# A change to a kernel

A Trainium2 kernel in Tile. Each change is traced through the code before it is run; then its result is given, and at the end why.

## The inputs

From the reference program:

~~~python
D_MODEL = 1024
BATCH = 1
SEQ = 256
DEPTH = 2
GRID_W = 64
CTX_LEN = 256
N_HEADS = 8
N_KV_HEADS = 2
HEAD_DIM = 128
Q_PER_KV = N_HEADS // N_KV_HEADS
ROPE_THETA = 10000.0
Q_BLOCK = 128
GLA_HEADS = 4
GLA_DK = D_MODEL // 2 // GLA_HEADS
GLA_DV = D_MODEL // GLA_HEADS
GLA_RANK = 16
GLA_TAU = 16.0
GLA_CHUNK = 64
CONV_CH = D_MODEL
CONV_WIDTH = 31
D_FF = -(-8 * D_MODEL // (3 * 256)) * 256
ALPHA = (2.0 * DEPTH) ** 0.25
BETA = (8.0 * DEPTH) ** -0.25
NORM_EPS = 1e-6
ATT_Q = N_HEADS * HEAD_DIM
ATT_KV = N_KV_HEADS * HEAD_DIM
GLA_K = GLA_HEADS * GLA_DK
GLA_V = GLA_HEADS * GLA_DV
N_BRANCH = 3
MEM_SPLITS = (ATT_KV, ATT_KV, GLA_K, GLA_V, 2 * GLA_RANK)
REST_SPLITS = (ATT_Q, GLA_K, GLA_V, 2 * CONV_CH, N_BRANCH * D_MODEL)
MEM_COLS = sum(MEM_SPLITS)
IN_COLS = MEM_COLS + sum(REST_SPLITS)
kernel_name = 'hybrid_gla_conformer_gqa_diffusion_trunk'
_drawn_inputs = setup_inputs
def setup_inputs(seed: int = 0) -> dict:
    key = jax.random.key(seed)
    ks = jax.random.split(key, 27)
    def nrm(i, shape, scale):
        return jax.random.normal(ks[i], shape, jnp.float32) * scale
    D = D_MODEL
    L = DEPTH
    return {
        'x': nrm(0, (BATCH, SEQ, D), 1.0),
        'c': nrm(1, (BATCH, D), 1.0),
        'ctx': nrm(2, (BATCH, CTX_LEN, D), 1.0),
        'c_ctx': nrm(3, (D,), 1.0),
        'w_ada': nrm(4, (L, D, 6 * D), 0.3 * D ** -0.5),
        'b_ada': nrm(5, (L, 6 * D), 0.02),
        'w_in': nrm(6, (L, D, IN_COLS), D ** -0.5),
        'q_norm': 1.0 + nrm(7, (L, HEAD_DIM), 0.02),
        'k_norm': 1.0 + nrm(8, (L, HEAD_DIM), 0.02),
        'w_att_o': nrm(9, (L, ATT_Q, D), ATT_Q ** -0.5),
        'gla_w_a2': nrm(10, (L, 2, GLA_RANK, GLA_K), GLA_RANK ** -0.5),
        'gla_b_a': nrm(11, (L, 2, GLA_K), 0.5),
        'gla_norm': 1.0 + nrm(12, (L, GLA_DV), 0.02),
        'w_gla_o': nrm(13, (L, GLA_V, D), GLA_V ** -0.5),
        'conv_w_dw': nrm(14, (L, CONV_WIDTH, 1, CONV_CH), CONV_WIDTH ** -0.5),
        'conv_b_dw': nrm(15, (L, CONV_CH), 0.02),
        'conv_ln_g': 1.0 + nrm(16, (L, CONV_CH), 0.02),
        'conv_ln_b': nrm(17, (L, CONV_CH), 0.02),
        'w_conv_o': nrm(18, (L, CONV_CH, D), CONV_CH ** -0.5),
        'w_out': nrm(19, (L, D, D), BETA * D ** -0.5),
        'ln1_g': 1.0 + nrm(20, (L, D), 0.02),
        'ln1_b': nrm(21, (L, D), 0.02),
        'w_ff_gate': nrm(22, (L, D, D_FF), D ** -0.5),
        'w_ff_up': nrm(23, (L, D, D_FF), D ** -0.5),
        'w_ff_down': nrm(24, (L, D_FF, D), BETA * D_FF ** -0.5),
        'ln2_g': 1.0 + nrm(25, (L, D), 0.02),
        'ln2_b': nrm(26, (L, D), 0.02),
    }
def setup_inputs(seed=0):
    import zlib
    import numpy as np
    out = dict(_drawn_inputs(seed))
    spreads = {}
    factors = {'ctx': 8.0,
     'c_ctx': 8.0,
     'b_ada': 6.691,
     'q_norm': 8.0,
     'k_norm': 8.0,
     'w_att_o': 7.242,
     'gla_w_a2': 8.0,
     'gla_b_a': 8.0,
     'gla_norm': 28.108,
     'conv_b_dw': 8.0,
     'conv_ln_g': 29.324,
     'conv_ln_b': 28.357}
    for name, (base, spread) in spreads.items():
        noise = np.random.default_rng([zlib.crc32(name.encode()), seed]).standard_normal(out[name].shape)
        drawn = base * np.exp(spread * noise) if base else spread * noise
        out[name] = jnp.asarray(drawn.astype(out[name].dtype))
    for name, factor in factors.items():
        out[name] = (out[name] * factor).astype(out[name].dtype)
    return out
~~~

## The kernel

This version passes the check below. Parts that the changes do not touch are left out, as marked.

~~~python
import math
import numpy as np
import concourse.bacc as bacc
import concourse.bass as bass
import concourse.tile as tile
from concourse import mybir
from concourse.bass_utils import run_bass_kernel_spmd
from concourse.masks import make_identity
F32 = mybir.dt.float32
F32R = mybir.dt.float32r
U8 = mybir.dt.uint8
BF16 = mybir.dt.bfloat16
AF = mybir.ActivationFunctionType
ALU = mybir.AluOpType
AX = mybir.AxisListType
DEPTH = 2
D = 1024
KC = 8
NH = 8
HD = 128
GH = 4
CW = 31
DFF = 2816
FC = DFF // 128
ALPHA = (2.0 * DEPTH) ** 0.25
EPS = 1e-6
QSCALE = 128 ** -0.5
CONV_LAG = (2500, 2500)
EVAC = 800
LATE = 40
NX_GLU, NX_FF = 2, 3
LEVELS = (1, 2, 4, 8, 16, 32, 64)
OFF = {1: 0, 2: 256, 4: 384, 8: 448, 16: 480, 32: 496, 64: 504, 128: 508}
NSUM = 510
FM_KG, FM_QG, FM_R, FM_GA, FM_GG, FM_GATE = 0, 4, 8, 16, 24, 32
C_TAP, C_CB, C_CG, C_CBETA, C_BA, C_GN, C_QN, C_KN, C_M1, C_M2, NCOL = 0, 248, 256, 264, 272, 280, 282, 283, 284, 285, 286
def cap(t, off, dims):
    a = t[:]
    return bass.AP(tensor=a.tensor, offset=a.offset + off, ap=[list(a.ap[0])] + [list(d) for d in dims])
def win(y, sel, off):
    return cap(y, sel.start * 271 + off, [[271, sel.stop - sel.start], [1, 256]])
class Trunk:
    BUFS = dict(hl=32, y=8, qt=8, kv=2, g=6, raw=5, whi=3, wlo=2, t4=4, tA=2, tB=4, pt=2, S=3, h1=3, sm=10, sa=8, sg=6, st=4,
                mc=4, cacc=1, jk=1)
    def __init__(self, nc, tc, I, O, pool, psum, cpool):
        self.nc, self.tc, self.I, self.O = nc, tc, I, O
        self.pool, self.psum, self.cpool = pool, psum, cpool
        self.n = 0
        self.fenced = self.lastmm = None
        self.bg = []
        self.ahead = 30
    def nm(self, s):
        self.n += 1
        return f"{s}_{self.n}"
    def T(self, tag, shape, dt=F32, name=None):
        return self.pool.tile(shape, dt, tag=tag, bufs=self.BUFS[tag], name=self.nm(name or tag))
    def pair(self, tag="hl"):
        return self.T(tag, [128, 512], F32R, name="hi"), self.T(tag, [128, 512], F32R, name="lo")
    def PS(self, tag, shape=(128, 512)):
        return self.psum.tile(list(shape), F32, tag=tag, bufs=dict(mm=4, tr=2, sd=2)[tag], name=self.nm(tag))
    def step(self, n=1):
        for _ in range(n):
            for g in self.bg[:2]:
                try:
                    next(g)
                except StopIteration:
                    self.bg.remove(g)
    def rstd(self, out, in_, mul, add, n, tag="sm"):
        nc = self.nc
        t = self.T(tag, [128, 4])
        if mul is None:
            nc.gpsimd.tensor_scalar(out=t[:, :n], in0=in_, scalar1=add, scalar2=None, op0=ALU.add)
        else:
            nc.gpsimd.tensor_scalar(out=t[:, :n], in0=in_, scalar1=mul, scalar2=add, op0=ALU.mult, op1=ALU.add)
        nc.gpsimd.tensor_tensor(out=out, in0=t[:, :n], in1=self.mhalf.to_broadcast([128, n]), op=ALU.pow)
    def split(self, hi, lo, src, eng=None):
        nc = self.nc
        nc.scalar.activation(out=hi, in_=src, func=AF.Copy)
        (eng or nc.vector).tensor_tensor(out=lo, in0=src, in1=hi.bitcast(F32), op=ALU.subtract)
    def wload(self, src, n=1024):
        nc, tc = self.nc, self.tc
        with tc.high_priority(offset=self.ahead):
            raw = self.T("raw", [128, 1024])
            nc.sync.dma_start(out=raw[:, :n], in_=src)
            hi = self.T("whi", [128, 1024], F32R)
            lo = self.T("wlo", [128, 1024], F32R)
            self.split(hi[:, :n], lo[:, :n], raw[:, :n])
        return hi, lo
    def wload_hl(self, src):
        nc = self.nc
        with self.tc.high_priority(offset=self.ahead):
            raw = self.T("raw", [128, 1024])
            nc.sync.dma_start(out=raw, in_=src)
            his, los = [], []
            for kk in range(2):
                hi, lo = self.pair()
                self.split(hi, lo, raw[:, kk * 512:(kk + 1) * 512])
                his.append(hi)
                los.append(lo)
        return his, los
    def evac(self):
        return self.tc.high_priority(offset=EVAC)
    def after(self, i, name):
        self.tc.add_manual_dep(i.ins, name, mybir.DependencyInfo(
            mybir.DependencyClass.NoSync, mybir.DependencyReason.DATA), reason="order")
    def mm(self, *a, **k):
        i = self.nc.tensor.matmul(*a, **k)
        if self.fenced is not None:
            self.after(i, self.fenced)
            self.fenced = None
        self.lastmm = i.ins.name
    def fence(self):
        self.fenced = self.lastmm
    def mm3(self, ps, w, xs, first, last):
        (wh, wl), (xh, xl) = w, xs
        mm = self.mm
        mm(ps, wh, xh, start=first, stop=False)
        mm(ps, wh, xl, start=False, stop=False)
        mm(ps, wl, xh, start=False, stop=last)
    def fm(self, src, ps, mov, m=128):
        hi, lo = self.wload(src, KC * m)
        for k in range(KC):
            s = slice(k * m, (k + 1) * m)
            self.mm3(ps, (hi[:, s], lo[:, s]), mov[k], k == 0, k == KC - 1)
    def tm(self, srcs, stat, tiles, tail, done, pre=None, ncol=512, deep=False):
        pss = [self.PS("mm") for _ in tiles]
        nk = 2 * len(srcs)
        mm = self.mm
        def part(i, t, j, hi, lo):
            o = pss[i][:, :ncol]
            for kk in range(2):
                k = 2 * j + kk
                s = slice(kk * ncol, (kk + 1) * ncol)
                wh, wl = (hi[kk], lo[kk]) if deep and j >= len(srcs) - tail else (hi[:, s], lo[:, s])
                xh, xl = stat(t, k)
                mm(o, xh, wh, start=(k == 0), stop=False)
                mm(o, xh, wl, start=False, stop=False)
                mm(o, xl, wh, start=False, stop=(k == nk - 1))
        for j in range(len(srcs) - tail):
            if pre:
                pre(j)
# ... lines 142 to 145 left out
        ws = []
        for j in range(len(srcs) - tail, len(srcs)):
            if pre:
                pre(j)
            ws.append(self.wload_hl(srcs[j]) if deep else self.wload(srcs[j], 2 * ncol))
        for i, t in enumerate(tiles):
            for j, (hi, lo) in enumerate(ws):
                part(i, t, len(srcs) - tail + j, hi, lo)
            done(i, t, pss[i])
            if i < tail:
                self.step()
    def consts(self):
        nc, I, cp = self.nc, self.I, self.cpool
        def C(name, shape, dt=F32):
            return cp.tile(shape, dt, name=name)
        self.xin = []
        self.ident = C("ident", [128, 128])
        make_identity(nc, self.ident)
        self.mhalf = C("mhalf", [128, 1])
        nc.vector.memset(self.mhalf, -0.5)
        self.onecol = C("onecol", [128, 1])
        nc.vector.memset(self.onecol, 1.0 / D)
        self.onesD = C("onesD", [128, 128])
        nc.vector.memset(self.onesD, 1.0 / D)
        self.sel = C("sel", [128, 2])
        for g in range(2):
            nc.vector.tensor_reduce(out=self.sel[:, g:g + 1], in_=self.ident[:, 16 * g:128:32], op=ALU.add, axis=AX.X)
        self.sc = C("sc", [128, KC, 32])
        self.masks = C("masks", [128, len(LEVELS), 128], U8)
    def load_consts(self):
        nc, I = self.nc, self.I
        mf = self.T("t4", [128, len(LEVELS), 128], name="mf")
        nc.sync.dma_start(out=mf, in_=I["masks"])
        nc.vector.tensor_copy(self.masks, mf)
    def layer_consts(self, l):
        nc, I = self.nc, self.I
        cols = self.cpool.tile([128, NCOL], F32, tag="cols", bufs=1, name=self.nm("cols"))
        nc.sync.dma_start(out=cols, in_=I["cols"][l])
        for a, n in ((C_TAP, 8 * CW), (C_CG, 16), (C_GN, 2)):
            nc.vector.tensor_scalar(out=cols[:, a:a + n], in0=cols[:, a:a + n], scalar1=0.5, scalar2=None,
                                    op0=ALU.mult)
        self.col = cols
        qk = self.T("h1", [128, 2, 128], name="qk")
        nc.sync.dma_start(out=qk, in_=I["qknorm"][l].unsqueeze(0).to_broadcast([128, 2, 128]))
        cs = self.T("t4", [128, 2, 2, 128], name="cs")
        nc.sync.dma_start(out=cs, in_=I["cossin"])
        rope = self.T("t4", [128, 2, 2, 2, 128], name="rope")
        self.rope = [rope[:, i] for i in range(2)]
        for w in range(2):
            for t in range(2):
                nc.gpsimd.tensor_tensor(out=self.rope[w][:, t], in0=cs[:, t],
                                        in1=qk[:, w:w + 1, :].to_broadcast([128, 2, 128]), op=ALU.mult)
    def silu_c(self):
        nc = self.nc
        c = self.T("tB", [128, KC, 32])
        nc.sync.dma_start(out=c, in_=self.I["cc"])
        t = self.T("tB", [128, KC, 32])
        nc.scalar.activation(out=t, in_=c, func=AF.Tanh, scale=0.5)
        nc.vector.tensor_scalar(out=t, in0=t, scalar1=0.5, scalar2=0.5, op0=ALU.mult, op1=ALU.add)
        nc.vector.tensor_tensor(out=self.sc, in0=t, in1=c, op=ALU.mult)
    def ada_head(self, l, res):
        nc, I = self.nc, self.I
        b = self.T("mc", [128, 2, 2, KC], name="b0")
        nc.sync.dma_start(out=b, in_=I["b0"][l])
        nc.vector.tensor_scalar(out=b[:, :, 1, :], in0=b[:, :, 1, :], scalar1=1.0, scalar2=None, op0=ALU.add)
        mc = self.T("mc", [128, 32], name="modcol")
        res[(l, 0)] = mc
        for j in range(4):
            ps = self.PS("sd")
            for i in range(4):
                if l == 0 and j % 2:
                    raw = [self.T("qt", [128, 512], name="ada") for _ in range(2)]
                    for kk in range(2):
                        nc.sync.dma_start(out=raw[kk], in_=I["w_ada0"][l, j, i][:, kk * 512:(kk + 1) * 512])
                else:
                    raw = self.T("raw" if l else "t4", [128, 1024], name="ada")
                    nc.sync.dma_start(out=raw, in_=I["w_ada0"][l, j, i])
                    raw = [raw[:, :512], raw[:, 512:]]
                for kk in range(2):
                    k = 2 * i + kk
                    g = k % 4
                    nc.tensor.matmul(ps[32 * g:32 * g + 32, :], self.sc[:, k, :], raw[kk],
                                     start=(k < 4), stop=(k >= 4))
                yield
            m = self.T("cacc", [128, 512], name="m")
            nc.vector.tensor_copy(m, ps)
            tr = self.PS("tr", (128, 8))
            for t in range(4):
                nc.tensor.matmul(tr[:, 2 * t:2 * t + 2], m[:, t * 128:(t + 1) * 128], self.sel, start=True, stop=True)
            nc.vector.tensor_tensor(out=mc.rearrange("p (s h k) -> p s h k", s=2, h=2)[:, :, :, 2 * j:2 * j + 2],
                                    in0=tr.rearrange("p (h t s) -> p s h t", h=2, t=2),
                                    in1=b[:, :, :, 2 * j:2 * j + 2], op=ALU.add)
            yield
    def ada_gen(self, l, r, res):
        nc, I = self.nc, self.I
        ps = self.PS("mm")
        for k in range(KC):
            for hf in range(2):
# ... lines 244 to 258 left out
        mc = self.T("mc", [128, 32], name="modcol")
# ... lines 260 to 273 left out
    def stats(self, st):
        nc = self.nc
        mv = self.T("sm", [128, 2])
        nc.vector.bn_aggr(out=mv, in_=st)
        rs = self.T("sm", [128, 1])
        self.rstd(rs, mv[:, 1:2], None, EPS, 1)
        return mv, rs
# ... lines 281 to 320 left out
    def roped(self, x, c, tab, n, eng):
        eng.tensor_tensor(out=c, in0=x, in1=tab[:, 0:1, :].to_broadcast([128, n, 128]), op=ALU.mult)
        eng.tensor_tensor(out=x, in0=x, in1=tab[:, 1:2, :].to_broadcast([128, n, 128]), op=ALU.mult)
        sw = x.rearrange("p n (i two) -> p n i two", two=2)
        cw = c.rearrange("p n (i two) -> p n i two", two=2)
        eng.tensor_tensor(out=cw, in0=cw, in1=sw[:, :, :, ::-1], op=ALU.add)
    def q_proc(self, t, n, ps, rope):
        nc = self.nc
        ss = self.T("sm", [128, 4])
        sc = self.cpool.tile([128, 4], F32, tag="qsc", bufs=16, name=self.nm("qsc"))
# ... lines 331 to 348 left out
    def attend(self, st, n, oa, ntok):
# ... lines 350 to 353 left out
        P = {}
# ... lines 355 to 371 left out
        def values(hh, tt):
            h = 4 * n + hh
            t = 2 * st + tt
            p = P.pop((hh, tt))
            tr = self.PS("tr", (128, 4, 128))
            for c in range(nkc):
                nc.tensor.transpose(tr[:, c, :], p[:, c * 128:(c + 1) * 128], self.ident)
            pt = self.T("pt", [128, 4, 128], name="pt")
            nc.scalar.activation(out=pt[:, :nkc], in_=tr[:, :nkc, :], func=AF.Copy)
            po = self.PS("sd", (128, 128))
            for c in range(nkc):
                nc.tensor.matmul(po, self.v[:, ko // 128 + c, n * 128:(n + 1) * 128],
                                 pt[:, c, :], start=(c == 0), stop=(c == nkc - 1))
            cpg = 512 // ntok
            hi, lo = oa[h // cpg]
            a = (h % cpg) * 256 + t * 128
# ... lines 388 to 396 left out
    def gla_prep(self, h):
        nc = self.nc
        ea = [self.T("tB", [128, 512], name="ea") for _ in range(2)]
        sums = [self.T("t4", [128, 2, NSUM], name="sums") for _ in range(2)]
        w = self.T("h1", [128, 2, 128], name="w2raw")
        nc.sync.dma_start(out=w[:, 0, :], in_=self.I["w2"][self.l, h])
        nc.scalar.activation(out=w[:, 1, :].bitcast(F32R), in_=w[:, 0, :], func=AF.Copy)
        w2 = self.T("S", [128, 256], F32R, name="w2")
        nc.vector.scalar_tensor_tensor(out=w2[:, :128], in0=w[:, 1, :], scalar=self.col[:, C_M1:C_M1 + 1],
                                       in1=w[:, 0, :], op0=ALU.mult, op1=ALU.add)
        for d in range(2):
            ps = self.PS("sd")
            nc.tensor.matmul(ps, w2[64 * d:64 * d + 64, :128], self.glrT[64 * d:64 * d + 64, :], start=True, stop=True)
            b = self.col[:, C_BA + d * 4 + h:C_BA + d * 4 + h + 1]
            nc.scalar.activation(out=ea[d], in_=ps, func=AF.Abs, bias=b)
# ... lines 412 to 414 left out
        for d in range(2):
            nc.scalar.activation(out=ea[d], in_=ea[d], func=AF.Exp, scale=-1.0)
        for d in range(2):
            nc.scalar.activation(out=ea[d], in_=ea[d], func=AF.Ln, bias=1.0)
        for s in (1, 0):
            for d in range(2):
                g = sums[s][:, d, 0:256]
                nc.vector.tensor_tensor(out=g, in0=g, in1=ea[d][:, s * 256:(s + 1) * 256], op=ALU.subtract)
            for lev in LEVELS:
                a, n = OFF[lev], 256 // lev
                nc.vector.tensor_tensor(out=sums[s][:, :, a + n:a + n + n // 2], in0=sums[s][:, :, a:a + n:2],
                                        in1=sums[s][:, :, a + 1:a + n:2], op=ALU.add)
            nc.scalar.activation(out=sums[s], in_=sums[s], func=AF.Exp, scale=1.0 / 16)
        return sums
    def gla_head(self, h, kq, vg, og, last, me):
        nc = self.nc
        W = 256
        E = self.gla_prep(h)
        yield
        while self.bg[0] is not me[0]:
            yield
        X, at = {}, {}
        order = (1, 0)
        for s in order:
            X[s] = self.T("kv", [128, 4, W], name="X")
            nc.scalar.activation(out=cap(X[s], W, [[2 * W, 2], [1, W]]),
                                 in_=kq[s][:, 0:1, :].to_broadcast([128, 2, W]), func=AF.Copy)
            if last and s == 1:
                continue
            nc.vector.tensor_tensor(out=cap(X[s], 2 * W, [[-2 * W, 2], [1, W]]), in0=E[s][:, :, 0:W],
                                    in1=kq[s][:, 1:2, :].to_broadcast([128, 2, W]), op=ALU.mult)
            at[s] = self.T("h1", [128, 2, 128], name="at")
            ps = self.PS("sd", (128, 2, 128))
            for c in range(2):
                a = slice(c * 128, (c + 1) * 128)
                nc.tensor.matmul(ps[:, c, :], kq[s][:, 0, a], kq[s][:, 1, a], start=True, stop=True)
            nc.vector.scalar_tensor_tensor(out=at[s], in0=ps, scalar=2.0,
                                           in1=self.ident.unsqueeze(1).to_broadcast([128, 2, 128]),
                                           op0=ALU.mult, op1=ALU.mult)
        yield
        for i, lev in enumerate(LEVELS):
            nb = W // (2 * lev)
            for s in order:
                full = not (last and s == 1)
                if full:
                    ps = self.PS("sd", (128, 2, 128))
                    dims = [[2 * W + lev, 2], [1, lev]]
                    if 64 // lev > 1:
                        dims = [[2 * lev, 64 // lev]] + dims
                    if lev == 1:
                        kk = kq[s][:, 0, :]
                    else:
                        kk = self.T("h1", [128, W], name="kk")
                        dk = [[2 * lev, nb], [2 * W + lev, 2], [1, lev]]
                        nc.scalar.activation(out=cap(kk, 0, [[2 * lev, nb], [lev, 2], [1, lev]]), in_=cap(X[s], W, dk),
                                             func=AF.Copy)
                    for c in range(2):
                        nc.tensor.matmul(ps[:, c, :], kk[:, c * 128:(c + 1) * 128], cap(X[s], c * 128, dims),
                                         start=True, stop=True)
                    nc.vector.copy_predicated(at[s], self.masks[:, i:i + 1, :].to_broadcast([128, 2, 128]), ps)
                o = OFF[lev]
                if full:
                    a = cap(X[s], 2 * W + lev, [[W, 2], [2 * lev, nb], [1, lev]])
                    t = cap(E[s], o, [[NSUM, 2], [2, nb], [0, lev]])
                else:
                    a = cap(X[s], 3 * W + lev, [[2 * lev, nb], [1, lev]])
                    t = cap(E[s], NSUM + o, [[2, nb], [0, lev]])
                nc.vector.tensor_tensor(out=a, in0=a, in1=t, op=ALU.mult)
                if full:
                    a = cap(X[s], 0, [[W, 2], [2 * lev, nb], [1, lev]])
                    t = cap(E[s], NSUM + o + 1, [[-NSUM, 2], [2, nb], [0, lev]])
                else:
                    a = cap(X[s], W, [[2 * lev, nb], [1, lev]])
                    t = cap(E[s], o + 1, [[2, nb], [0, lev]])
                nc.vector.tensor_tensor(out=a, in0=a, in1=t, op=ALU.mult)
            if i % 2:
                yield
        S = {}
        for s in order:
            need = [(0, 0), (1, 1)] if s == 0 else [(0, 0), (0, 1), (1, 1), (1, 0)]
            tr = self.PS("tr", (128, 4, 128))
            for i, (d, c) in enumerate(need):
                nc.tensor.transpose(tr[:, i, :], X[s][:, 1 + 2 * d, c * 128:(c + 1) * 128], self.ident)
            kt = self.T("tB", [128, 4, 128], name="kt")
            nc.scalar.activation(out=kt[:, :len(need)], in_=tr[:, :len(need)], func=AF.Copy)
            before = {}
            if s == 0:
                before[(0, 0)], before[(1, 1)] = S[0], S[1]
            for r in range(len(need) // 2):
                up = self.PS("sd", (128, 2, 256))
                for d in range(2):
                    i = r if d == 0 else len(need) // 2 + r
                    c = need[i][1]
                    nc.tensor.matmul(up[:, d, :], kt[:, i, :], vg[s][:, c, :], start=True, stop=True)
                    new = self.T("S", [128, 256], name="S")
                    old = before.get((d, c))
                    if old is None:
                        nc.scalar.activation(out=new, in_=up[:, d, :], func=AF.Copy)
                    else:
                        e = E[s][:, d, NSUM - 2 + c:NSUM - 1 + c]
# ... lines 515 to 522 left out
            if last and s == 1:
                continue
            tr = self.PS("tr", (128, 2, 2, 128))
            for c in range(2):
                a = slice(c * 128, (c + 1) * 128)
                ps = self.PS("sd")
                ops = [(at[s][:, c, :], vg[s][:, c, :])]
                for d in range(2):
                    if before.get((d, c)) is not None:
                        ops.append((X[s][:, 2 - 2 * d, a], before[(d, c)]))
                for i, (l, r) in enumerate(ops):
                    nc.tensor.matmul(ps[:, :256], l, r, start=(i == 0), stop=(i == len(ops) - 1))
                on = self.T("h1", [128, 256], name="on")
                ss = self.T("sg", [128, 1])
                nc.scalar.activation(out=on, in_=ps[:, :256], func=AF.Square, accum_out=ss)
                rs = self.T("sg", [128, 1])
                self.rstd(rs, ss, 1.0 / 256, EPS, 1, "sg")
                nc.scalar.activation(out=on, in_=ps[:, :256], func=AF.Copy, scale=rs)
                for e in range(2):
                    nc.tensor.transpose(tr[:, e, c, :], on[:, e * 128:(e + 1) * 128], self.ident)
            for e in range(2):
                o = og[2 * h + e] if not last else og[h]
                a = slice(s * W, (s + 1) * W) if not last else slice(e * W, (e + 1) * W)
                nc.scalar.activation(out=o[:, a], in_=tr[:, e].rearrange("p c t -> p (c t)"), func=AF.Copy,
                                     scale=self.col[:, C_GN + e:C_GN + e + 1])
            yield
    def conv_gen(self, ys, grp, ntok, hl):
        nc = self.nc
        cpg = 512 // ntok
        y = ys[grp]
        for ci in range(cpg):
            k = grp * cpg + ci
            tap = lambda t: self.col[:, C_TAP + k * CW + t:C_TAP + k * CW + t + 1]
            cb = self.col[:, C_CB + k:C_CB + k + 1]
            sel = slice(0, 2) if cpg == 1 else slice(ci, ci + 1)
            n = 2 if cpg == 1 else 1
            acc = self.T("cacc", [128, n, 256], name="acc")
            nc.vector.tensor_scalar(out=acc, in0=win(y, sel, 0), scalar1=tap(0), scalar2=cb,
                                    op0=ALU.mult, op1=ALU.add)
            order = [t for t in range(1, CW) if t != 15] + [15]
            for i, t in enumerate(order):
                out = win(y, sel, 15) if t == 15 else acc
                nc.vector.scalar_tensor_tensor(out=out, in0=win(y, sel, t), scalar=tap(t), in1=acc,
                                               op0=ALU.mult, op1=ALU.add)
                if i % 8 == 7:
                    yield
            yv = win(y, sel, 15)
            if k == 0:
                nc.gpsimd.tensor_copy(self.csum_v(ntok), yv)
            else:
                nc.gpsimd.tensor_tensor(out=self.csum_v(ntok), in0=self.csum_v(ntok), in1=yv, op=ALU.add)
            yield
    def csum_v(self, ntok):
        return self.csum.rearrange("p (s t) -> p s t", t=256)[:, :ntok // 256, :]
    def conv_fin(self, ys, ntok, hl):
        nc = self.nc
        cpg = 512 // ntok
        ng = KC // cpg
        pm = self.PS("sd")
        nc.tensor.matmul(pm[:, :ntok], self.onesD, self.csum[:, :ntok], start=True, stop=True)
        nt = ntok // 128
        pv = self.PS("sd")
        acc = self.csum
        for g in range(ng):
            yv = win(ys[g], slice(0, 2), 15)
            mean = pm.rearrange("p (s t) -> p s t", t=256) if cpg == 1 else \
                pm[:, :256].unsqueeze(1).to_broadcast([128, 2, 256])
            nc.vector.tensor_tensor(out=yv, in0=yv, in1=mean, op=ALU.subtract)
            sq = self.T("tB", [128, 2, 256], name="sq")
            nc.scalar.activation(out=sq, in_=yv, func=AF.Square)
            av = acc.rearrange("p (s t) -> p s t", t=256)
            if g == 0:
                nc.gpsimd.tensor_copy(av, sq)
            else:
                nc.gpsimd.tensor_tensor(out=av, in0=av, in1=sq, op=ALU.add)
            yield
        if cpg == 2:
            nc.gpsimd.tensor_tensor(out=acc[:, :256], in0=acc[:, :256], in1=acc[:, 256:], op=ALU.add)
        for t in range(nt):
            nc.tensor.matmul(pv[:, t:t + 1], acc[:, t * 128:(t + 1) * 128], self.onecol, start=True, stop=True)
        var = self.T("sg", [128, 4])
        nc.vector.tensor_copy(var[:, :nt], pv[:, :nt])
        rs = self.T("sg", [128, 4])
        self.rstd(rs[:, :nt], var[:, :nt], None, EPS, nt, "sg")
        dg = self.T("tB", [128, 4, 128], name="dg")
        for t in range(nt):
            nc.vector.tensor_scalar(out=dg[:, t, :], in0=self.ident, scalar1=rs[:, t:t + 1], scalar2=float(D),
                                    op0=ALU.mult, op1=ALU.mult)
        pr = self.PS("sd")
        for t in range(nt):
            nc.tensor.matmul(pr[:, t * 128:(t + 1) * 128], self.onesD, dg[:, t, :], start=True, stop=True)
        yield
        for g in range(ng):
            yv = win(ys[g], slice(0, 2), 15)
            r = pr.rearrange("p (s t) -> p s t", t=256) if cpg == 1 else \
                pr[:, :256].unsqueeze(1).to_broadcast([128, 2, 256])
            nc.vector.tensor_tensor(out=yv, in0=yv, in1=r, op=ALU.mult)
            th = self.T("pt", [128, 2, 256], name="th")
            for out, func in ((th, AF.Tanh), (yv, AF.Identity)):
                for ci in range(cpg):
                    k = g * cpg + ci
                    sel = slice(0, 2) if cpg == 1 else slice(ci, ci + 1)
                    nc.scalar.activation(out=out[:, sel], in_=yv[:, sel], func=func,
                                         scale=self.col[:, C_CG + k:C_CG + k + 1],
                                         bias=self.col[:, C_CBETA + k:C_CBETA + k + 1])
            nc.vector.scalar_tensor_tensor(out=yv, in0=th, scalar=1.0, in1=yv, op0=ALU.add, op1=ALU.mult)
            hi = self.T("hl", [128, 512], F32R, name="cvh")
            lo = self.T("hl", [128, 512], F32R, name="cvl")
            self.split(hi.rearrange("p (s t) -> p s t", t=256), lo.rearrange("p (s t) -> p s t", t=256), yv)
            hl.append((hi, lo))
            yield
    def post_load(self, t, xsrc, tags):
        u = [self.T(g, [128, 512], name="u") for g in tags]
        for n in range(2):
            self.nc.sync.dma_start(out=u[n], in_=xsrc[t][:, n * 512:(n + 1) * 512])
        return u, self.T("st", [128, 2, 6])
    def post_a(self, us, n, ps, fs, gate):
        nc = self.nc
        u, st = us
        nc.vector.scalar_tensor_tensor(out=ps, in0=ps, scalar=fs, in1=gate[:, n * 512:(n + 1) * 512],
                                       op0=ALU.mult, op1=ALU.mult)
        nc.vector.scalar_tensor_tensor(out=u[n], in0=u[n], scalar=ALPHA, in1=ps, op0=ALU.mult, op1=ALU.add)
        nc.vector.bn_stats(out=st[:, n, :], in_=u[n])
    def post_b(self, t, us, ln, xdst, nxt, tag):
# ... lines 647 to 650 left out
        for n in range(2):
            a = slice(n * 512, (n + 1) * 512)
            nc.vector.scalar_tensor_tensor(out=u[n], in0=u[n], scalar=mv[:, 0:1], in1=ln[0][:, a],
                                           op0=ALU.subtract, op1=ALU.mult)
# ... lines 655 to 658 left out
        if nxt is None:
            return
        mv, rs = self.stats(st)
        xn = [self.T(tag, [128, 512], name="xn") for _ in range(2)]
# ... lines 663 to 667 left out
    def out_phase(self, srcs, stat, tiles, fs, l, lni, xsrc, xdst, nxt, hook):
        nc, I = self.nc, self.I
        ln = []
        for i in range(2):
            b = self.T("t4", [128, 1024], name="lnb")
            nc.sync.dma_start(out=b, in_=I["lnrows"][l, 2 * lni + i].unsqueeze(0).to_broadcast([128, 1024]))
            ln.append(b)
        for st in range(len(tiles) // 2):
# ... lines 676 to 681 left out
                def done(i, t, ps):
                    self.post_a(us[t], n, ps, fs, gate)
                    if n == 1:
                        self.post_b(t, us[t], ln, xdst, nxt, "g" if st == 0 and lni == 0 else "tB")
# ... lines 686 to 690 left out
        nc, tc, I, O = self.nc, self.tc, self.I, self.O
# ... lines 692 to 718 left out
    def mixer_in(self, l, xn, mod):
        h = [self.pair() for _ in range(KC)]
        mc = mod.pop((l, 0))
        def prep(s, ks=range(0, KC, 2)):
            self.modulate([xn[2 * s], xn[2 * s + 1]], s, mc[:, s * 16:s * 16 + 8],
                          mc[:, s * 16 + 8:s * 16 + 16], lambda k: h[k], lambda k: s * 256, ks)
        return h, prep
    def layer(self, l, xn, mod, x0, x1, x2, mgd):
        nc, tc, I = self.nc, self.tc, self.I
        last = l == DEPTH - 1
        tiles = [0, 1] if last else [0, 1, 2, 3]
        ntok = 128 * len(tiles)
# ... lines 731 to 736 left out
        def step(n=1):
            if ada:
                try:
                    next(ada[0])
                except StopIteration:
                    ada.pop(0)
            self.step(n)
        def movs(units):
            return [(units[k // cpg][0][:, (k % cpg) * ntok:(k % cpg + 1) * ntok],
                     units[k // cpg][1][:, (k % cpg) * ntok:(k % cpg + 1) * ntok])
                    for k in range(len(units) * cpg)]
        def group(src, g, mov, sl=None):
            ps = self.PS("mm")
            for ci in range(cpg):
                if sl is None:
                    self.fm(src(g * cpg + ci), ps[:, ci * ntok:(ci + 1) * ntok], mov)
                else:
                    self.fm(src(g * cpg + ci), ps[:, sl], [(a[:, sl], b[:, sl]) for a, b in mov])
                step()
            return ps
        def staged(first, total, prep, body):
            for st in range(2):
                if st:
                    prep(st)
                for g in range(first):
                    sl = slice(st * 256, st * 256 + 256)
                    body(g, sl, sl)
            for g in range(first, total):
                body(g, slice(0, 512), None)
# ... lines 766 to 772 left out
        self.csum = self.cpool.tile([128, 512], F32, tag="csum", bufs=1, name=self.nm("csum"))
# ... lines 774 to 792 left out
        def kv(pre=None):
            self.kT = self.T("kv", [128, 2, 512], name="kT")
            self.v = self.T("kv", [128, 4, 256], name="v")
            self.tm([I["wkv"][l, j] for j in range(4)], stat, [0, 1, 2, 3], tail=1 if pre else 2,
                    done=lambda i, t, ps: self.k_proc(t, ps, t < 2), pre=pre)
        def start(j):
            for s in range(2):
                prep1(s, (2 * j,))
            for _ in range(5):
                next(self.ada0, None)
        def qkv():
            if last:
                prep1(1)
                kv()
            for n in range(2):
                self.tm([I["wq"][l, n, j] for j in range(4)], stat, tiles, tail=2,
                        done=lambda i, t, ps: self.q_proc(t, n, ps, t < 2))
                for st in range(ntok // 256):
                    a = self.attend(st, n, oa, ntok)
                    self.bg.append(a)
                    attn.append(a)
# ... lines 814 to 825 left out
        self.glrT = self.cpool.tile([128, 512], F32R, tag="glrT", bufs=1, name=self.nm("glrT"))
# ... lines 827 to 897 left out
        def finish(gens):
            while any(g in self.bg for g in gens):
                self.step()
# ... lines 901 to 906 left out
        def mid():
            finish(heads[:1])
            gla_in(2)
        branch(0, oa, 0, None, mid)
        sg, ogs = [], []
        def gates():
            for g in range(ng):
                pg = group(wfm(FM_GATE + 8), g, hx)
                th = self.T("y", [128, 557], name="sg")
                tv = cap(th, 0, [[1, 512]])
                with self.evac():
                    nc.scalar.activation(out=tv, in_=pg, func=AF.Tanh, scale=0.5)
                sg.append(tv)
        def outs():
            for g in range(ng):
                pr = group(wfm(FM_R), g, hx)
                t = self.T("hl" if last else "tA", [128, 512], name="rs")
                with self.evac():
                    nc.scalar.activation(out=t, in_=pr, func=AF.Tanh, scale=0.5)
                    nc.vector.scalar_tensor_tensor(out=t, in0=t, scalar=1.0, in1=pr, op0=ALU.add, op1=ALU.mult)
                ogs.append(t)
                if not last:
                    gated(g)
        def gated(g):
            t = ogs[g]
            nc.vector.tensor_tensor(out=t, in0=t, in1=og[g], op=ALU.mult)
            ogs[g] = pair()
            self.split(*ogs[g], t)
# ... lines 935 to 955 left out
        def tok(units):
            def f(t, k):
                o = (k % cpg) * ntok + t * 128
                return units[k // cpg][0][:, o:o + 128], units[k // cpg][1][:, o:o + 128]
            return f
        mc, mc2 = mod.pop((l, 1)), mod.pop((l, 2))
        xm = {}
        h2 = []
        def prep2(s):
            if not h2:
                h2.extend(pair() for _ in range(ng))
            self.modulate([xm.pop(2 * s), xm.pop(2 * s + 1)], s, mc[:, s * 16 + 8:s * 16 + 16],
                          mc2[:, s * 16:s * 16 + 8], lambda k: h2[k // cpg],
                          lambda k: (k % cpg) * ntok + s * 256)
        self.out_phase([[I["wout"][l, n, j] for j in range(4)] for n in range(2)], tok(mg), tiles, 0.5, l, 0,
                       x0, x1, xm, lambda: prep2(0))
# ... lines 972 to 977 left out
        def ffn(g, sl, only):
# ... lines 979 to 984 left out
            nc.vector.tensor_tensor(out=th[:, sl], in0=th[:, sl], in1=pu[:, sl], op=ALU.mult)
            if len(act) <= g:
                if g < 8:
                    act.append(pair("hl"))
                elif g < 12:
                    act.append(tuple(cap(self.T("y", [128, 557], F32R), 0, [[1, 512]]) for _ in range(2)))
                elif g < 16:
                    act.append(pair("qt"))
                elif g < 18:
                    x = self.T("kv", [128, 2, 512], F32R)
                    act.append((x[:, 0, :], x[:, 1, :]))
                elif g < 21:
                    act.append(pair("g"))
                else:
                    x = self.T("t4", [128, 2, 512], F32R)
                    act.append((x[:, 0, :], x[:, 1, :]))
            hi, lo = act[g]
            self.split(hi[:, sl], lo[:, sl], th[:, sl])
        if last:
            for g in range(FC // cpg):
                ffn(g, slice(0, 512), None)
        else:
            staged(NX_FF, FC // cpg, prep2, ffn)
        while ada:
            step()
        def next_in():
            self.nexth = self.mixer_in(l + 1, xn, mod)
            self.nexth[1](0)
        self.out_phase([[I["wdown"][l, n, j] for j in range(FC // 2)] for n in range(2)], tok(act), tiles, 0.5,
                       l, 1, x1, x2, None if last else xn, next_in)
def rope_tables():
    t = np.arange(256)
    row = (t // 64).astype(np.float32)
    col = (t % 64).astype(np.float32)
    inv = (np.float32(10000.0) ** (-np.arange(0, 64, 2, dtype=np.float32) / np.float32(64))).astype(np.float32)
    ang = np.concatenate([row[:, None] * inv, col[:, None] * inv], axis=-1).astype(np.float32)
    c, s = np.cos(ang).astype(np.float32), np.sin(ang).astype(np.float32)
    ce = np.repeat(c, 2, axis=1)
    se = np.stack([s, -s], axis=-1).reshape(256, 128)
    cs = np.stack([ce, se], axis=1).reshape(2, 128, 2, 128)
    return np.ascontiguousarray(cs.transpose(1, 0, 2, 3))
def level_masks():
    j = np.arange(128)[:, None]
    i = np.arange(128)[None, :]
    m = [((j // (2 * s) == i // (2 * s)) & (j // s != i // s)) for s in LEVELS]
    return np.ascontiguousarray(np.stack(m, axis=1).astype(np.float32))
def pack(x, c, ctx, c_ctx, w_ada, b_ada, w_in, q_norm, k_norm, w_att_o, gla_w_a2, gla_b_a, gla_norm, w_gla_o,
         conv_w_dw, conv_b_dw, conv_ln_g, conv_ln_b, w_conv_o, w_out, ln1_g, ln1_b, w_ff_gate, w_ff_up, w_ff_down,
         ln2_g, ln2_b):
    L = DEPTH
    f = lambda a: np.ascontiguousarray(a)
    def fmaj(w, m=128):
        l, k, n = w.shape
        return f(w.reshape(l, k // 128, 128, n // m, m).transpose(0, 3, 2, 1, 4).reshape(l, n // m, 128, k // 128 * m))
    def tmaj(w, n=512):
        l, k, nn = w.shape
        kk = 1024 // n
        return f(w.reshape(l, k // (128 * kk), kk, 128, nn // n, n).transpose(0, 4, 1, 3, 2, 5)
                 .reshape(l, nn // n, k // (128 * kk), 128, 1024))
    col = lambda a, n: a.reshape(L, n, 128).transpose(0, 2, 1)
    taps = conv_w_dw.reshape(L, CW, 8, 128).transpose(0, 3, 2, 1).reshape(L, 128, 8 * CW)
    row = np.arange(128) % 64
    lows = np.broadcast_to(-np.stack([row // 16 == 1, row // 32 == 1], axis=1).astype(np.float32), (L, 128, 2))
    cols = np.concatenate([
        taps, col(conv_b_dw, 8), col(conv_ln_g, 8), col(conv_ln_b, 8),
        gla_b_a.reshape(L, 2, 4, 128).transpose(0, 3, 1, 2).reshape(L, 128, 8),
        col(gla_norm, 2), q_norm.reshape(L, 128, 1), k_norm.reshape(L, 128, 1), lows], axis=2)
    w2 = np.zeros((L, 4, 2, 4, 16, 128), np.float32)
    w2[:, :, :, :3] = gla_w_a2.reshape(L, 2, 16, 4, 128).transpose(0, 3, 1, 2, 4)[:, :, :, None]
    w2 = w2.reshape(L, 4, 128, 128)
    glr = np.concatenate([2048 + 16 * d + np.arange(16) for d in (0, 0, 0, 0, 1, 1, 1, 1)])
    cc = np.concatenate([np.broadcast_to(a.reshape(8, 128).T[:, :, None], (128, 8, 16)) for a in (c, c_ctx)], axis=2)
    w0 = f(w_ada[:, :, :2048].reshape(L, 4, 2, 128, 2, 4, 256).transpose(0, 5, 1, 3, 2, 4, 6).reshape(L, 4, 4, 128, 1024))
    b0 = f(np.broadcast_to(b_ada[:, :2048].reshape(L, 1, 2, 8, 128).transpose(0, 4, 1, 2, 3), (L, 128, 2, 2, 8)))
    b = np.broadcast_to(b_ada.reshape(L, 3, 4, 1, 512), (L, 3, 4, 32, 512)).reshape(L, 3, 128, 512)
    fm_cols = np.concatenate([np.arange(512, 1024), np.arange(3104, 3616), np.arange(3616, 4640),
                              np.arange(4640, 5664), np.arange(5664, 6688), np.arange(6688, 9760)])
    return {
        "x": f(np.concatenate([x[0], ctx[0]], axis=0).reshape(4, 128, D)),
        "cc": f(cc), "w_ada": f(w_ada[:, :, 2048:]), "w_ada0": w0, "b0": b0, "b_ada": f(b[:, 1:]),
        "masks": level_masks(), "cossin": rope_tables(), "cols": f(cols), "w2": w2,
        "qknorm": f(np.stack([q_norm, k_norm], axis=1)),
        "lnrows": f(np.stack([ln1_g, ln1_b, ln2_g, ln2_b], axis=1)),
        "wfm": fmaj(w_in[:, :, fm_cols]),
        "wkv": tmaj(w_in[:, :, 0:512])[:, 0], "wvg": tmaj(w_in[:, :, 1024:2048], 256),
        "wglr": fmaj(w_in[:, :, glr])[:, 0], "wq": tmaj(w_in[:, :, 2080:3104]),
        "wbr": f(np.stack([fmaj(w_att_o), fmaj(w_gla_o), fmaj(w_conv_o)], axis=1)),
        "wout": tmaj(w_out), "wff": f(np.stack([fmaj(w_ff_gate), fmaj(w_ff_up)], axis=1)), "wdown": tmaj(w_ff_down),
    }
def kernel(**inputs):
    arrays = pack(**{k: np.asarray(v) for k, v in inputs.items()})
    nc = bacc.Bacc("TRN2", target_bir_lowering=False, num_devices=1)
    I = {k: nc.dram_tensor("in_" + k, a.shape, mybir.dt.from_np(a.dtype), kind="ExternalInput").ap()
         for k, a in arrays.items()}
    O = {"out": nc.dram_tensor("out_x", (2, 128, D), F32, kind="ExternalOutput").ap()}
    with tile.TileContext(nc) as tc:
        with tc.tile_pool(name="cp", bufs=1) as cpool, tc.tile_pool(name="sb", bufs=1) as pool, \
                tc.tile_pool(name="ps", bufs=1, space=bass.MemoryType.PSUM) as psum:
            Trunk(nc, tc, I, O, pool, psum, cpool).run()
    r = run_bass_kernel_spmd(nc, [{"in_" + k: a for k, a in arrays.items()}], core_ids=[0])
    return r.results[0]["out_x"].reshape(1, 256, D)
~~~

## The check

Each version is built for the chip and then run in the instruction-level simulator with its race detector on. The run must end, and the outputs must be finite and agree with the reference within bounds. A version can fail by a data race, a semaphore race, a deadlock, NaN or inf, wrong values, a read of memory that it has not written, or a refusal by the build. The simulator fills memory that was never written with NaN and refuses most reads of bytes that still belong to an earlier tile. Tile gives a tile its slot at its first write; tiles of one tag take their slots in the order in which the code first writes them, while other ready work may be reordered; a deadlock over slots is found when the kernel is built. The race detector takes semaphore waits and drains, with what follows from them, as order. Queue order serves between TensorE's matmuls and transposes, except in the row-tile case below; on another engine it does not order a compute instruction's write after an earlier compute instruction's read, whatever the distance. It also counts as data races, when nothing orders them, two engines on one PSUM bank and 32-partition quadrant, reads included; two matmuls from different row tiles of one tiling mode into one bank and quadrant; and two Pool instructions in which different Q7 cores both read or both write the same 16 partitions, the cores being counted from each operand's start partition. A wait on an engine's compute instruction covers its earlier compute instructions. Most reads of SBUF or PSUM bytes last written under another tensor's name are refused, padding included.

## Change 1, to the kernel above

~~~diff
--- before.py
+++ after.py
@@ -27,7 +27,7 @@
 QSCALE = 128 ** -0.5
 CONV_LAG = (2500, 2500)
 EVAC = 800
-LATE = 40
+LATE = 100
 NX_GLU, NX_FF = 2, 3
 LEVELS = (1, 2, 4, 8, 16, 32, 64)
 OFF = {1: 0, 2: 256, 4: 384, 8: 448, 16: 480, 32: 496, 64: 504, 128: 508}
@@ -41,7 +41,7 @@
     return cap(y, sel.start * 271 + off, [[271, sel.stop - sel.start], [1, 256]])
 class Trunk:
     BUFS = dict(hl=32, y=8, qt=8, kv=2, g=6, raw=5, whi=3, wlo=2, t4=4, tA=2, tB=4, pt=2, S=3, h1=3, sm=10, sa=8, sg=6, st=4,
-                mc=4, cacc=1, jk=1)
+                mc=4, cacc=1, jk=1, near=2)
     def __init__(self, nc, tc, I, O, pool, psum, cpool):
         self.nc, self.tc, self.I, self.O = nc, tc, I, O
         self.pool, self.psum, self.cpool = pool, psum, cpool
@@ -165,18 +165,18 @@
         nc.vector.memset(self.mhalf, -0.5)
         self.onecol = C("onecol", [128, 1])
         nc.vector.memset(self.onecol, 1.0 / D)
-        self.onesD = C("onesD", [128, 128])
-        nc.vector.memset(self.onesD, 1.0 / D)
         self.sel = C("sel", [128, 2])
         for g in range(2):
             nc.vector.tensor_reduce(out=self.sel[:, g:g + 1], in_=self.ident[:, 16 * g:128:32], op=ALU.add, axis=AX.X)
         self.sc = C("sc", [128, KC, 32])
-        self.masks = C("masks", [128, len(LEVELS), 128], U8)
+        self.masks = C("masks", [128, 416], U8)
+        self.two = C("two", [128, 32])
     def load_consts(self):
         nc, I = self.nc, self.I
-        mf = self.T("t4", [128, len(LEVELS), 128], name="mf")
+        mf = self.T("t4", [128, 448], name="mf")
         nc.sync.dma_start(out=mf, in_=I["masks"])
-        nc.vector.tensor_copy(self.masks, mf)
+        nc.vector.tensor_copy(self.masks, mf[:, :416])
+        nc.vector.tensor_copy(self.two, mf[:, 416:])
     def layer_consts(self, l):
         nc, I = self.nc, self.I
         cols = self.cpool.tile([128, NCOL], F32, tag="cols", bufs=1, name=self.nm("cols"))
@@ -433,7 +433,7 @@
         yield
         while self.bg[0] is not me[0]:
             yield
-        X, at = {}, {}
+        X, at, near = {}, {}, {}
         order = (1, 0)
         for s in order:
             X[s] = self.T("kv", [128, 4, W], name="X")
@@ -443,24 +443,25 @@
                 continue
             nc.vector.tensor_tensor(out=cap(X[s], 2 * W, [[-2 * W, 2], [1, W]]), in0=E[s][:, :, 0:W],
                                     in1=kq[s][:, 1:2, :].to_broadcast([128, 2, W]), op=ALU.mult)
-            at[s] = self.T("h1", [128, 2, 128], name="at")
-            ps = self.PS("sd", (128, 2, 128))
+            near[s] = self.T("near", [128, 2, 32])
+            ps = self.PS("sd", (128, 2, 32))
             for c in range(2):
-                a = slice(c * 128, (c + 1) * 128)
-                nc.tensor.matmul(ps[:, c, :], kq[s][:, 0, a], kq[s][:, 1, a], start=True, stop=True)
-            nc.vector.scalar_tensor_tensor(out=at[s], in0=ps, scalar=2.0,
-                                           in1=self.ident.unsqueeze(1).to_broadcast([128, 2, 128]),
-                                           op0=ALU.mult, op1=ALU.mult)
+                for b in range(4):
+                    a = slice(c * 128 + b * 32, c * 128 + b * 32 + 32)
+                    nc.tensor.matmul(ps[b * 32:b * 32 + 32, c, :], kq[s][:, 0, a], kq[s][:, 1, a], start=True, stop=True)
+            nc.vector.tensor_tensor(out=near[s], in0=ps, in1=self.two.unsqueeze(1).to_broadcast([128, 2, 32]),
+                                    op=ALU.mult)
         yield
         for i, lev in enumerate(LEVELS):
             nb = W // (2 * lev)
             for s in order:
                 full = not (last and s == 1)
                 if full:
-                    ps = self.PS("sd", (128, 2, 128))
+                    n = 32 if lev < 32 else 128
+                    ps = self.PS("sd", (128, 2, n))
                     dims = [[2 * W + lev, 2], [1, lev]]
-                    if 64 // lev > 1:
-                        dims = [[2 * lev, 64 // lev]] + dims
+                    if n // 2 // lev > 1:
+                        dims = [[2 * lev, n // 2 // lev]] + dims
                     if lev == 1:
                         kk = kq[s][:, 0, :]
                     else:
@@ -469,9 +470,22 @@
                         nc.scalar.activation(out=cap(kk, 0, [[2 * lev, nb], [lev, 2], [1, lev]]), in_=cap(X[s], W, dk),
                                              func=AF.Copy)
                     for c in range(2):
-                        nc.tensor.matmul(ps[:, c, :], kk[:, c * 128:(c + 1) * 128], cap(X[s], c * 128, dims),
-                                         start=True, stop=True)
-                    nc.vector.copy_predicated(at[s], self.masks[:, i:i + 1, :].to_broadcast([128, 2, 128]), ps)
+                        for a in range(0, 128, n):
+                            nc.tensor.matmul(ps[a:a + n, c, :], kk[:, c * 128 + a:c * 128 + a + n],
+                                             cap(X[s], c * 128 + a, dims), start=True, stop=True)
+                    if lev == 32:
+                        at[s] = self.T("h1", [128, 2, 128], name="at")
+                        nc.scalar.activation(out=at[s], in_=ps, func=AF.Copy)
+                    elif lev == 64:
+                        m = self.masks[:, 160:288].unsqueeze(1).to_broadcast([128, 2, 128])
+                        nc.vector.copy_predicated(at[s], m, ps)
+                        m = self.masks[:, 288:416].rearrange("p (b i) -> p b i", b=4)
+                        for c in range(2):
+                            nc.vector.copy_predicated(at[s][:, c, :].rearrange("p (b i) -> p b i", b=4), m,
+                                                      near[s][:, c:c + 1, :].to_broadcast([128, 4, 32]))
+                    else:
+                        m = self.masks[:, i * 32:i * 32 + 32].unsqueeze(1).to_broadcast([128, 2, 32])
+                        nc.vector.copy_predicated(near[s], m, ps)
                 o = OFF[lev]
                 if full:
                     a = cap(X[s], 2 * W + lev, [[W, 2], [2 * lev, nb], [1, lev]])
@@ -579,7 +593,7 @@
         cpg = 512 // ntok
         ng = KC // cpg
         pm = self.PS("sd")
-        nc.tensor.matmul(pm[:, :ntok], self.onesD, self.csum[:, :ntok], start=True, stop=True)
+        nc.tensor.matmul(pm[:, :ntok], self.onecol.to_broadcast([128, 128]), self.csum[:, :ntok], start=True, stop=True)
         nt = ntok // 128
         pv = self.PS("sd")
         acc = self.csum
@@ -610,7 +624,7 @@
                                     op0=ALU.mult, op1=ALU.mult)
         pr = self.PS("sd")
         for t in range(nt):
-            nc.tensor.matmul(pr[:, t * 128:(t + 1) * 128], self.onesD, dg[:, t, :], start=True, stop=True)
+            nc.tensor.matmul(pr[:, t * 128:(t + 1) * 128], self.onecol.to_broadcast([128, 128]), dg[:, t, :], start=True, stop=True)
         yield
         for g in range(ng):
             yv = win(ys[g], slice(0, 2), 15)
@@ -1027,7 +1041,9 @@
     j = np.arange(128)[:, None]
     i = np.arange(128)[None, :]
     m = [((j // (2 * s) == i // (2 * s)) & (j // s != i // s)) for s in LEVELS]
-    return np.ascontiguousarray(np.stack(m, axis=1).astype(np.float32))
+    near = [a[:, :32] | a[:, 32:64] | a[:, 64:96] | a[:, 96:] for a in m[:5] + [j == i]]
+    return np.ascontiguousarray(np.concatenate(near[:5] + [m[6], j // 32 == i // 32, near[5] * 2], axis=1)
+                                .astype(np.float32))
 def pack(x, c, ctx, c_ctx, w_ada, b_ada, w_in, q_norm, k_norm, w_att_o, gla_w_a2, gla_b_a, gla_norm, w_gla_o,
          conv_w_dw, conv_b_dw, conv_ln_g, conv_ln_b, w_conv_o, w_out, ln1_g, ln1_b, w_ff_gate, w_ff_up, w_ff_down,
          ln2_g, ln2_b):
~~~

### Trace

1. The hunks in the diff's order.
   - `LATE` goes from 40 to 100. Its use is not printed.
   - `BUFS` gains `near=2`.
   - `consts`: `onesD` goes; `masks` becomes [128, 416] U8; `two` [128, 32] F32 is new.
   - `load_consts`: `mf` becomes [128, 448] in tag `t4`, with two copies out of it.
   - `gla_head`, head part: `near[s]` [128, 2, 32] replaces the early `at[s]`; `ps` of tag `sd` becomes (128, 2, 32), filled by eight matmuls of 32 columns.
   - `gla_head`, level loop: `n` is 32 below level 32 and 128 otherwise; `at[s]` (tag `h1`) is created at level 32; level 64 merges it with `near[s]`.
   - `conv_fin`: two matmuls take `self.onecol.to_broadcast([128, 128])` as stationary operand.
   - `level_masks`: a packed [128, 448] array.

2. Packed masks. `near[:5]` gives 5 × 32 = 160 columns, `m[6]` gives 160:288, the block mask `j // 32 == i // 32` gives 288:416, and `near[5] * 2` gives 416:448. The sum 448 equals the width of `mf`, so the DMA shapes agree. The list mixes bool and integer arrays, and `.astype(np.float32)` makes it F32 as before. `masks` takes 0:416 and `two` takes 416:448. The slices `i * 32` for i = 0..4 end at 160.

3. Does folding the columns lose the block? For level s ≤ 16, row j is set only at columns with equal `j // (2 * s)`, and 2s ≤ 32, so all lie in the 32-block of j. Example: j = 70, s = 16: columns 80..95, folded to 16..31. The matching `ps` row is partition 70 in block b = 2, whose columns are tokens 64..95. Column 16 there is token 80. The fold and the matmul blocks agree.

4. Diagonal start. `ps[b * 32:b * 32 + 32, c, :]` gets K = 128, M = 32, N = 32, for b = 0..3 and c = 0, 1. All 64 columns on 128 partitions are written before the `tensor_tensor` reads them. `two` is 2 where i = j % 32 and 0 elsewhere, so `near[s]` is twice the diagonal product, as the removed `scalar=2.0` with `ident` gave. Its operands are PSUM, one SBUF tensor and an SBUF output: legal for VectorE, with only one PSUM input.

5. Is an output at partition 96 with 32 columns legal, and do the flags hold? `ada_head` already uses `ps[32 * g:32 * g + 32, :]` with a 32-column F32 stationary operand. The Trainium skill's PSUM page says that `first_mm` clears written-bits over the bank in the written quadrants, but not data. The c = 1 matmul in quadrant b therefore clears bits of c = 0 and leaves its values. Nothing accumulates, as each has `start=True, stop=True`. The contraction spans all 128 rows, so there is one row tile only; different column tiles go to different quadrants. No bank conflict arises among the matmuls, and the later VectorE read is ordered by Tile's dependency on the tile.

6. Moving operand below level 32.
   - Level 1: n // 2 // lev = 16, dims `[[2, 16], [513, 2], [1, 1]]`, 32 elements.
   - Level 8: 2 groups, `[[16, 2], [520, 2], [1, 8]]`, 32 elements.
   - Level 16: the quotient is 1, so `[[528, 2], [1, 16]]`, 32 elements.
   - Level 32: n = 128, quotient 2, `[[64, 2], [544, 2], [1, 32]]`, 128 elements.
   - Level 64: `[[576, 2], [1, 64]]`, 128 elements.
   
   Offset `c * 128 + a` starts at a multiple of 32, hence of 2·lev, so the alternation between planes 0 and 2 keeps its phase. The largest address at level 1, c = 1, a = 96 is 224 + 30 + 513 = 767, inside 4·256 = 1024. The stationary slice ends at 128 + 96 + 32 = 256. In bounds.

7. Is `at[s]` fully right at the end? At level 32 ACT copies the whole `ps` without a mask. Level 64 overwrites where 64-blocks differ. The third mask overwrites the same-32-block squares with `near`. What remains from level 32 is same 64-block, other 32-block, exactly the old `m[5]`. Inside a 32-block, levels 1 to 16 cover every off-diagonal element and `two` the diagonal. The partition is complete.

8. Can the unmasked level-32 values overflow? They were already computed into `ps`. X is k or q times factors from `E`, an exponential of sums to which log-sigmoid terms contribute; part of `gla_prep` is left out. The printed `Exp` with scale 1/16 and the subtraction of `Ln(1 + exp(-|x|))` fit factors at most 1. Finite products follow if the unseen lines give min(x, 0), which the formula calls for.

9. Predicated copy shapes. Levels below 32: `near[s]` [128, 2, 32], mask broadcast [128, 2, 32], `ps` [128, 2, 32]. At the merge: output [128, 4, 32], mask [128, 4, 32], data `near[s][:, c:c + 1, :]` broadcast to [128, 4, 32]. All start at partition 0, so no quadrant mismatch. `near[s]` was last changed at level 16, before this read in program order, and Tile tracks it. `at[s]` is first written by ACT, then by VectorE; that cross-engine edge is Tile's too.

10. Slots of `h1` (3). Old order: at1, at0, then one slot for each `kk`. New order: `kk` with three slots through level 16; level 32 gives kk, at1, kk, at0; level 64 gives kk, kk in the third slot; then `on`. Each `kk` is released by its own matmuls, which need only an `sd` bank and X. When at0 needs a slot, at most at1 and a `kk` that drains are live. Does a fixed rotation break it? The old order would have put the second `kk` on at1's slot under such a rotation, so slots come from a free pool. Peak demand is not raised. In the last layer s = 1 skips both names, and the later `continue` precedes `at[1]`.

11. Slots of `near` (2). One head writes near[1] and near[0]; `while self.bg[0] is not me[0]` keeps the next head from its own until the former is gone. The last reads are at level 64 and need nothing from the next head. No cycle.

12. `conv_fin`. `onecol` is [128, 1] of 1/D, the same value as `onesD`. Broadcast gives a step of 0 over 128 columns, F32. Is a zero step legal as a stationary operand? The operand is a start address with step and count pairs, and even the fast weight load's range of column steps includes 0. fp32 does not use that path. Values are identical. No printed line still names `onesD`.

13. Space per partition: −512 (`onesD`), −480 (`masks`), +128 (`two`), +512 (`near`), a net saving of 352 bytes. `mf` at 1792 bytes is below the 4096 of `t4`.

14. `two` is first read before the first level's mask. Both are written in `load_consts`; the caller is in a left-out part of `layer`. Only a call between two adjacent parts of one generator would separate them, and no printed line suggests it.

15. `LATE`: its use is unseen. As a scheduling number it can move ready work, and Tile still makes the semaphores. A slot deadlock from a new order cannot be settled from the printed lines.

16. Names: `n`, `m` and `a` are rebound in the loop. Later uses of `a` reassign it first, and no printed later line in `gla_head` reads an old `n` or `m`.

17. Weighing. No step reached a fault. The riskiest new access is the unmasked copy into `at[s]`, closed by the two masks 160:288 and 288:416, which replace everything outside the level-32 squares. The remaining doubt is the zero-step stationary operand and the unseen effect of `LATE`. The forecast is that the version will pass.

Verdict before the run: it passes the check (chance of passing: 88 in 100).

### Result

The version passed the check.

## Why change 1 passed

A near version deadlocked:

~~~text
DeadlockException: Deadlock detected!
Tile cols_2188_10664 (needed by I-10665, InstDMACopy from kernel.py::185) is waiting for a slot of tag 'cols' of pool 'cp' (bufs=1); all of that tag's slots are held by cols_36_176.
Tile X_840_3672 (needed by I-3673, InstActivation from kernel.py::442) is waiting for a slot of tag 'kv' of pool 'sb' (bufs=2); all of that tag's slots are held by X_711_2971, X_715_2986.
Tile near_717_2990 (needed by I-3000, InstTensorTensor from kernel.py::455) is waiting for a slot of tag 'near' of pool 'sb' (bufs=1); all of that tag's slots are held by near_713_2975.
[cut]
~~~

From that version to this one:

~~~diff
--- before.py
+++ after.py
@@ -28,5 +28,5 @@
 CONV_LAG = (2500, 2500)
 EVAC = 800
-LATE = 40
+LATE = 100
 NX_GLU, NX_FF = 2, 3
 LEVELS = (1, 2, 4, 8, 16, 32, 64)
@@ -42,5 +42,5 @@
 class Trunk:
     BUFS = dict(hl=32, y=8, qt=8, kv=2, g=6, raw=5, whi=3, wlo=2, t4=4, tA=2, tB=4, pt=2, S=3, h1=3, sm=10, sa=8, sg=6, st=4,
-                mc=4, cacc=1, jk=1, near=1)
+                mc=4, cacc=1, jk=1, near=2)
     def __init__(self, nc, tc, I, O, pool, psum, cpool):
         self.nc, self.tc, self.I, self.O = nc, tc, I, O
@@ -166,6 +166,4 @@
         self.onecol = C("onecol", [128, 1])
         nc.vector.memset(self.onecol, 1.0 / D)
-        self.onesD = C("onesD", [128, 128])
-        nc.vector.memset(self.onesD, 1.0 / D)
         self.sel = C("sel", [128, 2])
         for g in range(2):
@@ -446,5 +444,4 @@
             nc.vector.tensor_tensor(out=cap(X[s], 2 * W, [[-2 * W, 2], [1, W]]), in0=E[s][:, :, 0:W],
                                     in1=kq[s][:, 1:2, :].to_broadcast([128, 2, W]), op=ALU.mult)
-            at[s] = self.T("h1", [128, 2, 128], name="at")
             near[s] = self.T("near", [128, 2, 32])
             ps = self.PS("sd", (128, 2, 32))
@@ -478,4 +475,5 @@
                                              cap(X[s], c * 128 + a, dims), start=True, stop=True)
                     if lev == 32:
+                        at[s] = self.T("h1", [128, 2, 128], name="at")
                         nc.scalar.activation(out=at[s], in_=ps, func=AF.Copy)
                     elif lev == 64:
@@ -596,5 +594,5 @@
         ng = KC // cpg
         pm = self.PS("sd")
-        nc.tensor.matmul(pm[:, :ntok], self.onesD, self.csum[:, :ntok], start=True, stop=True)
+        nc.tensor.matmul(pm[:, :ntok], self.onecol.to_broadcast([128, 128]), self.csum[:, :ntok], start=True, stop=True)
         nt = ntok // 128
         pv = self.PS("sd")
@@ -627,5 +625,5 @@
         pr = self.PS("sd")
         for t in range(nt):
-            nc.tensor.matmul(pr[:, t * 128:(t + 1) * 128], self.onesD, dg[:, t, :], start=True, stop=True)
+            nc.tensor.matmul(pr[:, t * 128:(t + 1) * 128], self.onecol.to_broadcast([128, 128]), dg[:, t, :], start=True, stop=True)
         yield
         for g in range(ng):
~~~

The easiest place to break is the pair of `near` tiles in `gla_head`. With `order = (1, 0)`, the first loop writes `near[1]` and then `near[0]`. Outside the case `last and s == 1`, both stay in use. Each takes `copy_predicated(near[s], m, ps)` at levels 1 to 16 and is last read at level 64, by the copies into `at[s][:, c, :]`.

The near version had `near=1`. Its message says `near_717_2990`, needed by I-3000, waits for a slot of tag `near` held by `near_713_2975`. These are `near[0]` and `near[1]` of one head: the name counter gives X_711, at 712, near_713, ps 714, X_715, at 716, near_717, which is the order of the first loop for s = 1 and then s = 0. `near[1]` frees its slot only after its level-64 reads, and before those its later levels need `sd` slots, both held by `ps` tiles of s = 0 whose readers wait for `near[0]`. Neither can advance. The `kv` wait of `X_840_3672` is likely a later head behind that one, since `X_711_2971` and `X_715_2986` are still held.

`near=2` supplies a slot for each. The next head asks for its own only after `while self.bg[0] is not me[0]`. In the last layer s = 1 takes no `near` at all.

The deciding rule is that tiles of one tag take slots at first write, in code order, and hold them to their last use. It comes from the stated check and the message. The near version gave no program, so nothing reached a chip.

The trace in hindsight. The forecast was right. Step 11 decided it: two slots of `near`, two tiles per head, last reads at level 64, and the `bg` gate before the next head. It did not spell out that one slot would already fail inside a single head. The recounts hold: 448 mask columns, largest address 767, net saving of 352 bytes. Steps 8, 14 and 15 rested on left-out lines of `gla_prep`, `layer` and the use of `LATE`. The pass settles, for the check, that `LATE = 100` makes no slot deadlock, that `two` is written before its read, and that the zero-step stationary operand is accepted. How the chip takes that operand was not run.

To carry over. When a change adds a pool tag whose tiles are created in one loop and used in later loops, count how many are live together, and compare that with `bufs` before looking at the gate to the next user.
